# A change to a kernel

A Trainium2 kernel in raw Bass. Each change is traced through the code before it is run; then its result is given, and at the end why.

## The inputs

From the reference program:

~~~python
D_MODEL = 1024
BATCH = 1
SEQ = 256
DEPTH = 2
HEAD_DIM = 64
BRANCH_WIDTH = D_MODEL
N_BRANCH = 3
SSM_INNER = BRANCH_WIDTH
SSM_HEAD_DIM = 64
SSM_HEADS = SSM_INNER // SSM_HEAD_DIM
SSM_GROUPS = 4
SSM_HEADS_PER_GROUP = SSM_HEADS // SSM_GROUPS
SSM_STATE = 128
SSM_CONV_DIM = SSM_INNER + 2 * SSM_GROUPS * SSM_STATE
CONV_WIDTH = 4
SSD_CHUNK = 128
SWA_HEADS = BRANCH_WIDTH // HEAD_DIM
SWA_KV_HEADS = 4
SWA_GROUP = SWA_HEADS // SWA_KV_HEADS
SWA_WINDOW = 128
SWA_BLOCK = 128
FOX_HEADS = BRANCH_WIDTH // HEAD_DIM
FOX_BLOCK = 128
ROPE_THETA = 10000.0
NORM_EPS = 1e-6
IN_SIZES = (SSM_CONV_DIM, SSM_INNER, SSM_HEADS,
            SWA_HEADS * HEAD_DIM, SWA_KV_HEADS * HEAD_DIM, SWA_KV_HEADS * HEAD_DIM, BRANCH_WIDTH,
            FOX_HEADS * HEAD_DIM, FOX_HEADS * HEAD_DIM, FOX_HEADS * HEAD_DIM, FOX_HEADS, BRANCH_WIDTH,
            N_BRANCH * D_MODEL)
N_IN = sum(IN_SIZES)
DEPTH_2 = 1
MEM_LEN = 256
SSM_WIDTH = 512
SSM_GROUP = 16
SSM_STATE_2 = 64
def setup_inputs(seed=0):
    out = dict(first_inputs(seed))
    for name, value in second_inputs(seed + 1).items():
        if name != "x":
            out[name + "_2"] = value
    return out
def setup_inputs(seed=0):
    import zlib
    import numpy as np
    out = dict(_drawn_inputs(seed))
    spreads = {}
    factors = {'sinks': 3.731,
     'g_mem_2': 8.0,
     'lam_re_2': 64.0,
     'log_dt_2': 173.504,
     'c_im_2': 28.816,
     'g_q_2': 26.126,
     'g_k_2': 35.378,
     'g_qm_2': 6.594,
     'g_km_2': 7.961,
     'b_group_2': 52.976,
     'b_expert_2': 36.951,
     'lam_im_2': 8.0,
     'b_re_2': 8.0,
     'b_im_2': 8.0,
     'c_re_2': 8.0,
     'w_glu_2': 4.385,
     'g_ffn_2': 6.909}
    for name, (base, spread) in spreads.items():
        noise = np.random.default_rng([zlib.crc32(name.encode()), seed]).standard_normal(out[name].shape)
        drawn = base * np.exp(spread * noise) if base else spread * noise
        out[name] = __import__('jax').numpy.asarray(drawn.astype(out[name].dtype))
    for name, factor in factors.items():
        out[name] = (out[name] * factor).astype(out[name].dtype)
    return out
~~~

## The kernel

This version passes the check below. Parts that the changes do not touch are left out, as marked.

~~~python
from contextlib import ExitStack
import itertools
import numpy as np
import concourse.bass as bass
from concourse import mybir
F32 = mybir.dt.float32
F32R = mybir.dt.float32r
BF16 = mybir.dt.bfloat16
I32 = mybir.dt.int32
ALU = mybir.AluOpType
ACT = mybir.ActivationFunctionType
AX = mybir.AxisListType.X
ADD, SUB, MUL, MAX, MIN = ALU.add, ALU.subtract, ALU.mult, ALU.max, ALU.min
P = 128
D = 1024
S = 256
T = S // P
KD = D // P
TURNS = 0.15915494309189535
ROUND = 12582912.0
PI, HALF_PI = 3.1415925, 1.5707963267948966
TWO_PI = (6.28125, 0.0019350051879882812, 3.019916050561733e-07)
LATER, STRUCK = 1e37, -1e38
LAYERS = 2
AHEAD = 3
PK = 2
CH = 512
# ... lines 28 to 32 left out
HEADS, HD = 16, 64
KVH = 4
GROUPS, RPG = 4, 4
CONV_W = 4
U2, Q2, KVI2, QM2, GATES2 = 0, 512, 1024, 1476, 1988
N_IN2 = GATES2 + 3 * D
SG, SH, SN = 32, 16, 64
ST = SG * SN // P
TOPK = min(256, S // 4)
EXP, FF = 32, 512
NGRP, EPG = 4, 8
# ... lines 44 to 46 left out
class Lane:
    def __init__(self, sem, chained):
        self.sem, self.chained, self.queue, self.last = sem, chained, [], None
    def do(self, emit, after=()):
        after = [s for s in after if s is not None]
        if self.chained and self.last is not None:
            after.append(self.last)
        step = Step(self.sem)
        for s in after:
            s.needed = True
        self.queue.append((emit, after, step))
        self.last = step
        return step
    def count(self):
        n = 0
        for _, _, step in self.queue:
# ... lines 63 to 65 left out
    def emit(self, engine):
        seen = {}
        for emit, after, step in self.queue:
# ... lines 69 to 73 left out
            if step.needed and step.sem is self.sem:
                made.then_inc(self.sem, 1)
class Loads:
    def __init__(self, new_sem):
        self.new_sem, self.queue, self.sems = new_sem, [], {}
    def load(self, name, pairs, after=()):
        if name not in self.sems:
            self.sems[name] = [self.new_sem("dma_" + name), 0]
        entry = self.sems[name]
        after = [s for s in after if s is not None]
        for s in after:
            s.needed = True
        for out, src in pairs:
            entry[1] += 16
            self.queue.append((out, src, after, entry[0]))
        return Step(entry[0], entry[1])
    def emit(self, engine):
        seen = {}
        for out, src, after, sem in self.queue:
# ... lines 93 to 96 left out
            engine.dma_start(out, src).then_inc(sem, 16)
class Ring:
    def __init__(self, slots):
        self.slots, self.readers, self.at = slots, [[] for _ in slots], 0
        self.open = [False] * len(slots)
    def take(self):
        i = self.at % len(self.slots)
        self.at += 1
        if self.open[i]:
            raise ValueError("a slot is taken again before its last use was noted")
        self.open[i] = True
        return i, self.slots[i], self.readers[i]
    def done(self, i, steps):
        self.readers[i] = list(steps)
        self.open[i] = False
def bc(ap, n):
    return ap.unsqueeze(2).to_broadcast([ap.shape[0], ap.shape[1], n])
def build(nc, d, out):
    ctx = ExitStack()
    with ctx:
        def sb(name, cols, dt=F32):
            return ctx.enter_context(nc.sbuf_tensor(name, [P, cols], dt))
        def sem(name):
            return ctx.enter_context(nc.semaphore(name))
        pe, dve, act, pool = Lane(sem("pe"), False), Lane(sem("dve"), True), Lane(sem("act"), True), Lane(sem("pool"), True)
        sp = Loads(sem)
        consts = sb("consts", 1408)
        small_cols = sb("small_cols", d["cols"].shape[1])
# ... lines 125 to 128 left out
        R = [sb(f"r{i}", T * D) for i in range(11)]
# ... lines 130 to 133 left out
        rows = sb("rows", 320)
# ... lines 135 to 137 left out
        banks = [ctx.enter_context(nc.psum_tensor(f"bank{i}", [P, CH], F32)) for i in range(8)]
# ... lines 139 to 143 left out
        x3 = x_t[:, :].rearrange("p (t c) -> p t c", t=T)
        m3 = merged[:, :].rearrange("p (t c) -> p t c", t=T)
        hT = tuple(a[:, :].rearrange("p (k s) -> p k s", k=KD) for a in (h_hi, h_lo))
        yT = tuple(a[:, :].rearrange("p (k s) -> p k s", k=KD) for a in (y_hi, y_lo))
        wring, sring, bring = Ring(wslots), Ring(wsplit), Ring(bias_slots)
        bulk = Ring(banks[0:4])
        work = Ring(banks[4:7])
        mixed = Ring(banks[7:8])
        scr, gates = Ring(scratch[0:2]), Ring(scratch[2:4])
        cursor = [0]
        def stat(n):
            if cursor[0] + n > 1600:
                raise ValueError("statistics area is full")
            a = small[:, cursor[0]:cursor[0] + n]
            cursor[0] += n
            return a
        def now():
            return [l.last for l in (pe, dve, act, pool) if l.last is not None]
        def tok(ap):
            return ap.rearrange("p (t c) -> p t c", t=T)
        walk = [0]
        const_in = sp.load("consts", [(consts[:, 0:1408], d["consts"]), (small_cols[:, :], d["cols"])])
# ... lines 166 to 179 left out
        def sigmoid(dst, src, scale=1.0, after=()):
            a = act.do(lambda e: e.activation(dst, src, ACT.Tanh, scale=0.5 * scale), after=after)
            return dve.do(lambda e: e.tensor_scalar(dst, dst, 0.5, 0.5, MUL, ADD), after=[a])
        def log1p_exp_neg_abs(r, x, z, q, after=()):
# ... lines 184 to 194 left out
        def transposes(blocks, emit_out, after=(), width=4):
# ... lines 196 to 203 left out
        def rms_factor(src3, after=()):
            parts, ss, r, tmp = stat(2 * T), stat(T), stat(T), stat(T)
            i, squares, readers = scr.take()
            for t in range(T):
                for h in range(2):
                    s = act.do(lambda e, t=t, h=h: e.activation(squares[:, :], src3[:, t, h * CH:(h + 1) * CH], ACT.Square,
                               accum_out=parts[:, 2 * t + h:2 * t + h + 1]), after=list(after) + readers)
            scr.done(i, [s])
            dve.do(lambda e: e.tensor_reduce(ss, parts.rearrange("p (t h) -> p t h", h=2), AX, ADD), after=[s])
            return r, rsqrt(r, ss, 1.0 / D, tmp)
        def split(pair, src, after=()):
            hi, lo = pair
            a = act.do(lambda e: e.copy(hi, src), after=after)
            return [a, dve.do(lambda e: e.tensor_tensor(lo, src, hi.bitcast(F32), SUB), after=[a] + list(after))]
        def transpose_split(y3, pair, n_k, ready, free, col0=None):
# ... lines 219 to 235 left out
        def to_hT(src3, normed3, col0, after=(), dst=None, dst_free=None):
            r, s = rms_factor(src3, after)
            for t in range(T):
                s = dve.do(lambda e, t=t: e.tensor_scalar(normed3[:, t, :], src3[:, t, :], r[:, t:t + 1], None, MUL))
            return transpose_split(normed3, hT if dst is None else dst, KD, [s], hT_readers if dst is None else dst_free, col0)
        hT_readers, yT_readers = [], []
# ... lines 242 to 260 left out
        def product(out, stat_pair, mov_pair, first, last, after, shared=False):
# ... lines 262 to 265 left out
        def project(lhsT, src, rows_n, n, copy_out, after=(), bias=None, banks=None):
            k_n = rows_n // P
            banks = bulk if banks is None else banks
            out = [banks.take() for t in range(T)]
            if bias is not None:
                bi, brow, breaders = bring.take()
                b_in = sp.load(f"bias{bi}", [(brow[0:1, 0:n], bias)], after=breaders)
                for i, bank, readers in out:
                    s = pe.do(lambda e, bank=bank: e.matmul(bank[:, 0:n], ones[0:1, :], brow[0:1, 0:n],
                              start=True, stop=False), after=[b_in, const_in] + readers)
                bring.done(bi, [s])
            for k0 in range(0, k_n, PK):
                j, hi, lo, ready = piece(src[k0 * P:(k0 + PK) * P, :], n)
                for t, (i, bank, readers) in enumerate(out):
                    for k in range(PK):
                        kk = k0 + k
                        s = product(bank[:, 0:n], tuple(a[:, kk, t * P:(t + 1) * P] for a in lhsT), (hi[:, k, :], lo[:, k, :]),
                                    kk == 0 and bias is None, kk == k_n - 1, ready + readers + list(after))
                    if k0 + PK == k_n:
                        banks.done(i, copy_out(t, bank, s))
                sring.done(j, [s])
                yield
        def copy_to(dst3, c0, n):
            def f(t, bank, step):
                return [act.do(lambda e: e.copy(dst3[:, t, c0:c0 + n], bank[:, 0:n]), after=[step] + wait_for)]
# ... lines 291 to 301 left out
        def plain_to(dst3, c0, n, free, scale=None):
            def f(t, bank, step):
                if scale is None:
                    return [act.do(lambda e: e.copy(dst3[:, t, c0:c0 + n], bank[:, 0:n]), after=[step] + free)]
                return [act.do(lambda e: e.mul(dst3[:, t, c0:c0 + n], bank[:, 0:n], scale), after=[step] + free)]
            return f
# ... lines 308 to 344 left out
        def transpose_scaled(y3, yT, n_k, ready, free, col0=None):
            blocks = [y3[:, t, k * P:(k + 1) * P] for t in range(T) for k in range(n_k)]
            width = min(4, n_k)
            def copy_out(b0, n, bank, step):
                t, k = divmod(b0, n_k)
                dst = yT[:, k:k + n, t * P:(t + 1) * P]
                src = bank[:, 0:n * P].rearrange("p (k s) -> p k s", k=n)
                if col0 is None:
                    return [act.do(lambda e: e.copy(dst, src), after=[step] + free)]
                return [dve.do(lambda e: e.tensor_tensor(dst, src, bc(small_cols[:, col0 + k:col0 + k + n], P), MUL),
                               after=[step] + free)]
            transposes(blocks, copy_out, after=ready, width=width)
            return [act.last if col0 is None else dve.last]
        def attention(units, n_heads, dv, y3, v_of, ready, p_buf, pT_buf, sink=None, gated=False):
# ... lines 359 to 412 left out
            def finish(t, h0, h1, i, bank, s):
# ... lines 414 to 416 left out
                if sink is not None:
                    es = stat(n)
# ... lines 419 to 423 left out
                dst3 = dst.rearrange("p (h c) -> p h c", h=n)
# ... lines 425 to 431 left out
            a1, a2 = {}, {}
            n = len(units)
            for i in range(n + 2):
# ... lines 435 to 438 left out
                if i >= 2:
                    stage_pv(units[i - 2], *a2.pop(i - 2))
                yield 1
        def rope(dst, src, cos, sin, heads, tmp, half=HD // 2, free=()):
            def b(a):
                return a.unsqueeze(1).to_broadcast([P, heads, half])
            x1, x2 = src[:, :, 0:half], src[:, :, half:2 * half]
            t1, t2 = tmp[:, :, 0:half], tmp[:, :, half:2 * half]
            d1, d2 = dst[:, :, 0:half], dst[:, :, half:2 * half]
            dve.do(lambda e: e.tensor_tensor(t1, x2, b(sin), MUL), after=free)
            dve.do(lambda e: e.tensor_tensor(t2, x1, b(sin), MUL))
            dve.do(lambda e: e.tensor_tensor(d1, x1, b(cos), MUL))
            dve.do(lambda e: e.tensor_tensor(d2, x2, b(cos), MUL))
            dve.do(lambda e: e.tensor_tensor(d1, d1, t1, SUB))
            return dve.do(lambda e: e.tensor_tensor(d2, d2, t2, ADD))
        steps_of = []
        def together(main, side):
            if walk[0] == 0:
# ... lines 457 to 463 stand in the diff
                    next(main)
# ... lines 465 to 470 stand in the diff
            col = COLS1[l]
            base = now()
            rowp = d["rows"]
            r0 = ROWS1[l]
            row_in = sp.load("rows", [(rows[:, 0:5 * 16], rowp[:, r0:r0 + 5 * 16].to_broadcast([P, 5 * 16]))], after=base)
            dt_bias, a_log, d_skip, sinks, f_bias = (rows[:, 16 * i:16 * i + 16] for i in range(5))
            normed = tok(R[9][:, :])
            h_ready = to_hT(x3, normed, col["norm"], after=[x_in, dve.last])
            free = now()
            def seq(*sections):
                for f in sections:
                    yield from f
            def plain(c0, n, dst3, dcol, fr, scale=None):
                for o in range(0, n, CH):
                    m = min(CH, n - o)
                    yield from project(hT, w_in[:, c0 + o:c0 + o + m], D, m, plain_to(dst3, dcol + o, m, fr, scale), after=h_ready)
            def silu(c0, n, dst3, fr):
# ... lines 488 to 500 left out
            y_a, y_b, y_c = (tok(R[i][:, :]) for i in (5, 8, 3))
            def mamba():
                raw = [R[3][:, :].rearrange("p (k s) -> p k s", k=KD), R[4][:, :].rearrange("p (k s) -> p k s", k=KD)]
                conv = [R[0][:, :].rearrange("p (k s) -> p k s", k=KD), R[1][:, :].rearrange("p (k s) -> p k s", k=KD)]
                for half in range(2):
# ... lines 506 to 510 left out
                    for k in range(KD):
                        c = half * KD + k
                        u, o = raw[half][:, k, :], conv[half][:, k, :]
                        wc = [small_cols[:, col["conv"] + w * 16 + c:col["conv"] + w * 16 + c + 1] for w in range(CONV_W)]
                        bcol = small_cols[:, col["conv_b"] + c:col["conv_b"] + c + 1]
# ... lines 516 to 520 left out
                    src, e_t = R[half], R[3 + half]
# ... lines 522 to 642 left out
            def window():
# ... lines 644 to 659 left out
                ready = transpose_scaled(k_flat, kT, KVH, [dve.last], [dve.last])
# ... lines 661 to 678 left out
            def forget():
# ... lines 680 to 684 left out
                ready = transpose_scaled(ck, kT, KD, [act.last], free_b)
# ... lines 686 to 693 left out
                def scores(h, t, dst, after):
# ... lines 695 to 709 left out
                    bias_ring.done(i, [last])
                    return last
                units = [(t, h, 2, 2, scores, (t + 1) * P) for t in range(T) for q in range(0, HEADS, 4) for h in (q, q + 1)]
                yield from attention(units, HEADS, HD, y_c, lambda h, b: cv[:, b, h * HD:(h + 1) * HD],
                                     ready, [R[4][:, 0:CH], R[4][:, CH:2 * CH]], [R[4][:, 2 * CH:3 * CH], R[4][:, 3 * CH:4 * CH]], gated=True)
                y_ready["c"] = [dve.last]
                yield 1
            gb = d["rows"]
            g0 = ROWS1[l] + 80
            def mix(i, y, key, col0=None):
# ... lines 720 to 733 stand in the diff
            r0 = ROWS2["small"]
            n_small = 64 * 2 + 128 * 2 + NGRP + EXP
# ... lines 736 to 813 stand in the diff
                pass
            for _ in plain(KVI2, QM2 - KVI2, kvi, 0, start, h_ready):
                pass
            def head_norm(x_4, heads, c, gain, junk, after=()):
                ss, r, tmp = stat(heads), stat(heads), stat(heads)
                dve.do(lambda e: e.tensor_tensor(junk, x_4, x_4, MUL), after=after)
                dve.do(lambda e: e.tensor_reduce(ss, junk, AX, ADD))
                rsqrt(r, ss, 1.0 / c, tmp)
                dve.do(lambda e: e.tensor_tensor(x_4, x_4, bc(r, c), MUL))
                return dve.do(lambda e: e.tensor_tensor(x_4, x_4, gain.unsqueeze(1).to_broadcast([P, heads, c]), MUL))
            def sparse():
                dve.do(lambda e: e.tensor_scalar(g_q, g_q, HD ** -0.5, None, MUL), after=[row_in, act.last])
                rot = tok(R[7][:, :])
                tmp = R[8][:, 0:CH].rearrange("p (h c) -> p h c", h=8)
                def hv(a, h):
                    return a.rearrange("p (h c) -> p h c", h=h)
                for t in range(T):
# ... lines 831 to 833 left out
                    cs, sn = cs3[:, t, :], sn3[:, t, :]
# ... lines 835 to 842 left out
                ready = transpose_scaled(rot, aT, KD, [dve.last], [dve.last])
# ... lines 844 to 892 left out
            def memory():
                free = now()
                dve.do(lambda e: e.tensor_scalar(g_qm, g_qm, 128 ** -0.5, None, MUL), after=[act.last, kmv_ready])
                for t in range(T):
                    jv = R[8][:, 0:CH].rearrange("p (h c) -> p h c", h=4)
                    head_norm(qm3[:, t, :].rearrange("p (h c) -> p h c", h=4), 4, 128, g_qm, jv, after=free)
                    head_norm(kmv[:, t, 0:CH].rearrange("p (h c) -> p h c", h=4), 4, 128, g_km, jv)
# ... lines 900 to 903 left out
                ready = transpose_scaled(kmv[:, :, 0:CH], kT, 4, [dve.last], [])
# ... lines 905 to 907 left out
                units = [(t, h, 2, 1, scores, S) for t in range(T) for h in range(0, 4, 2)]
                yield from attention(units, 4, 128, y_m, lambda h, b: kmv[:, b, CH + h * 128:CH + (h + 1) * 128], ready,
                                     [R[9][:, 0:CH], R[9][:, CH:2 * CH]], [R[9][:, 2 * CH:3 * CH], R[9][:, 3 * CH:4 * CH]])
                ready2["mem"] = [dve.last]
                yield 1
            def ssm():
                free = now()
                uT = R[4][:, 0:D].rearrange("p (k s) -> p k s", k=4)
# ... lines 916 to 967 stand in the diff
                                   v[:, i, :], 0.0, MUL, ADD))
                    for o, x1, y1, op in ((vre, gre, gim, SUB), (vim, gim, gre, ADD)):
# ... lines 970 to 993 stand in the diff
                dve.do(lambda e: e.tensor_tensor(g1, g1, yf, MUL))
# ... lines 995 to 1002 stand in the diff
                        for kk in range(4):
                            s = pe.do(lambda e, j=j, k=k, kk=kk, bank=bank: e.matmul(bank[:, j * S:(j + 1) * S], w[:, kk, (k + j) * P:(k + j + 1) * P], ysT[:, kk, :],
                                      start=(kk == 0), stop=(kk == 3)), after=[y_ok, loaded] + readers)
                    a = sigmoid(g1[:, k * S:(k + 2) * S], bank[:, :], after=[s])
                    work.done(i, [act.last])
                ready2["ssm"] = [dve.do(lambda e: e.tensor_tensor(yf, yf, g1, MUL), after=[s, a])]
                yield 1
            ysT = R[4][:, D:2 * D].rearrange("p (k s) -> p k s", k=4)
            def mix(i, y, key, w):
                return gated_add(y, 4, w_in[:, GATES2 + i * D:GATES2 + (i + 1) * D], d[w], None, i == 1, ready2[key])
            merged_readers[:] = [pe.last]
            together(mix(1, y_dsa, "dsa", "w_up_dsa"), memory())
            together(mix(2, y_m, "mem", "w_up_mem"), ssm())
            ready2["ssm"] = split(tuple(a[:, 0:4, :] for a in yT), ysT, after=ready2["ssm"] + yT_readers)
            for _ in mix(0, None, "ssm", "w_up_ssm"):
                pass
            out_projection(d["w_out_2"])
            hT_readers[:] = [pe.last]
            h_ready = to_hT(x3, tok(R[0][:, :]), col["g_ffn"], after=[dve.last])
# ... lines 1022 to 1024 left out
            loaded = sp.load("r1", [(wr[:, :, 0:NGRP], d["w_group"].rearrange("(k p) n -> p k n", p=P)),
# ... lines 1026 to 1087 left out
            free = now()
# ... lines 1089 to 1092 left out
            def up(x):
                ai, hid, areaders = act_ring.take()
                hi_i, pair, hreaders = hid_ring.take()
                for w_name in ("w_gate", "w_up"):
                    out = [bulk.take() for _ in range(2)]
                    for k0 in range(0, KD, PK):
                        i, hi, lo, ready = piece(d[w_name][x][k0 * P:(k0 + PK) * P, :], FF)
                        for jj, (b, bank, readers) in enumerate(out):
# ... lines 1101 to 1105 left out
                            if k0 + PK == KD:
                                part = hid[:, jj * CH:(jj + 1) * CH]
# ... lines 1108 to 1114 left out
                done = split(pair, hid, after=[dve.last] + hreaders)
                act_ring.done(ai, done)
                return hi_i, tuple(a.rearrange("p (j s) -> p j s", j=4) for a in pair), done
            def down(x, hi_i, hid, ready):
                for n0 in range(0, D, CH):
                    def add(t, bank, step):
                        dst, cw = m3[:, t, n0:n0 + CH], comb3[:, t, x:x + 1]
                        if x == 0:
                            return [dve.do(lambda e: e.tensor_scalar(dst, bank[:, :], cw, None, MUL), after=[step] + free)]
                        return [dve.do(lambda e: e.scalar_tensor_tensor(dst, bank[:, :], cw, dst, MUL, ADD), after=[step])]
                    for _ in project(hid, d["w_down"][x][:, n0:n0 + CH], FF, CH, add, after=ready, banks=down_banks):
                        pass
                hid_ring.done(hi_i, [pe.last])
            down_banks = Ring(banks[4:8])
            down_banks.readers = [now() for _ in range(4)]
            pending = None
            for x in range(EXP):
                got = up(x)
                if pending is not None:
                    down(x - 1, *pending)
                pending = got
            down(EXP - 1, *pending)
            stores = []
            for t in range(T):
# ... lines 1139 to 1144 stand in the diff
        loads_mark, sem_marks = len(sp.queue), {n: e[1] for n, e in sp.sems.items()}
        for walk[0] in range(2):
            for lane, n, last in marks:
                del lane.queue[n:]
                lane.last = last
            del sp.queue[loads_mark:]
            for n, e in sp.sems.items():
                e[1] = sem_marks.get(n, 0)
            for ring in (wring, sring, bring, bulk, work, mixed, scr, gates):
                ring.at, ring.readers = 0, [[] for _ in ring.slots]
            hT_readers[:], yT_readers[:], merged_readers[:] = [], [], []
            for l in range(LAYERS):
                layer(l)
            final = second()
# ... lines 1159 to 1162 left out
        def _(e):
            sp.emit(e)
            e.wait_ge(final.sem, final.value)
        @block.tensor
        def _(e):
            pe.emit(e)
        @block.vector
        def _(e):
            dve.emit(e)
        @block.scalar
        def _(e):
            act.emit(e)
        @block.gpsimd
        def _(e):
            pool.emit(e)
def shape_constants():
# ... lines 1179 to 1187 left out
    pos = np.arange(S, dtype=np.float32)
    inv = (np.float32(10000.0) ** (-np.arange(0, HD, 2, dtype=np.float32) / np.float32(HD))).astype(np.float32)
    ang = pos[:, None] * inv[None, :]
# ... lines 1191 to 1196 left out
def kernel(**inputs):
# ... lines 1198 to 1202 left out
    cols, at = [], []
    def add(v):
        c0 = sum(x.shape[1] for x in cols)
# ... lines 1206 to 1215 left out
    rows, rat = [], []
    def addr(v):
        r0 = sum(len(x) for x in rows)
# ... lines 1219 to 1229 left out
    for part in ("re", "im"):
# ... lines 1231 to 1257 left out
~~~

## The check

Each version is built for the chip and then run in the instruction-level simulator with its race detector on. The run must end, and the outputs must be finite and agree with the reference within bounds. A version can fail by a data race, a semaphore race, a deadlock, NaN or inf, wrong values, a read of memory that it has not written, or a refusal by the build. The simulator fills memory that was never written with NaN and refuses most reads of bytes that still belong to an earlier tile.

## Change 1, to the kernel above

~~~diff
--- before.py
+++ after.py
@@ -457,7 +457,8 @@
                 steps_of.append([sum(1 for _ in main), sum(w for w in side)])
                 return
             n_main, shares = steps_of.pop(0)
-            given, due = 0, 0
+            next(main)
+            given, due = 1, 0
             for share in side:
                 due += share
                 while given < n_main and given * shares < due * n_main:
@@ -465,6 +466,91 @@
                     given += 1
             for _ in main:
                 pass
+        def prepare():
+            cursor[0] = 0
+            col = COLS2
+            start = now()
+            mem3 = tok(R[7][:, :])
+            mem_in = sp.load("r7", [(mem3[:, t, :], d["mem"][t * P:(t + 1) * P, :]) for t in range(T)], after=start)
+            memT = R[5][:, :].rearrange("p (k s) -> p k s", k=KD)
+            def sin_cos(sn, cs, x, n, tmp):
+                dve.do(lambda e: e.tensor_scalar(n, x, TURNS, ROUND, MUL, ADD))
+                dve.do(lambda e: e.tensor_scalar(n, n, ROUND, None, SUB))
+                for part in TWO_PI:
+                    dve.do(lambda e, part=part: e.scalar_tensor_tensor(x, n, -part, x, MUL, ADD))
+                dve.do(lambda e: e.tensor_scalar(x, x, PI, -PI, MIN, MAX))
+                s = act.do(lambda e: e.activation(sn, x, ACT.Sin), after=[dve.last])
+                dve.do(lambda e: e.scalar_tensor_tensor(tmp, x, -1.0, x, MUL, MAX))
+                dve.do(lambda e: e.tensor_scalar(tmp, tmp, -1.0, HALF_PI, MUL, ADD))
+                return act.do(lambda e: e.activation(cs, tmp, ACT.Sin), after=[dve.last])
+            pos_i, pos_f = R[10][:, 0:T + S].bitcast(I32), pos_rows[:, :]
+            pos_in = sp.load("pos", [(pos_i[:, 0:T], d["pos_col"]),
+                                     (pos_i[:, T:T + S], d["pos"].to_broadcast([P, S]))], after=start)
+            dve.do(lambda e: e.tensor_copy(pos_f, pos_i), after=[pos_in])
+            ang, sn2, cs2, tmp2, n2 = (stat(64) for _ in range(5))
+            inv = consts[:, 1024:1056]
+            for t in range(T):
+                dve.do(lambda e, t=t: e.tensor_scalar(ang[:, 32 * t:32 * t + 32], inv, pos_f[:, t:t + 1], None, MUL))
+            rope_ready = sin_cos(sn2, cs2, ang, n2, tmp2)
+            sn3, cs3 = sn2.rearrange("p (t f) -> p t f", t=T), cs2.rearrange("p (t f) -> p t f", t=T)
+            yield 1
+            r, s = rms_factor(mem3, [mem_in])
+            normed = tok(R[9][:, :])
+            for t in range(T):
+                s = dve.do(lambda e, t=t: e.tensor_scalar(normed[:, t, :], mem3[:, t, :], r[:, t:t + 1], None, MUL), after=start)
+            transpose_scaled(normed, memT, KD, [s], start, col["g_mem"])
+            yield 4
+            lre, lim, ldt = (small_cols[:, col[n]:col[n] + ST] for n in ("lam_re", "lam_im", "log_dt"))
+            dt5, rad, th, thn, tht, c5, s5, nr, ni, fr5, fi5, den = (stat(ST) for _ in range(12))
+            a = act.do(lambda e: e.activation(dt5, ldt, ACT.Exp), after=[const_in])
+            dve.do(lambda e: e.tensor_tensor(rad, lre, dt5, MUL), after=[a])
+            dve.do(lambda e: e.tensor_tensor(th, lim, dt5, MUL))
+            act.do(lambda e: e.activation(rad, rad, ACT.Exp), after=[dve.last])
+            sin_cos(s5, c5, th, thn, tht)
+            dve.do(lambda e: e.tensor_tensor(nr, rad, c5, MUL), after=[act.last])
+            dve.do(lambda e: e.tensor_scalar(nr, nr, -1.0, None, ADD))
+            dve.do(lambda e: e.tensor_tensor(ni, rad, s5, MUL))
+            dve.do(lambda e: e.tensor_tensor(den, lre, lre, MUL))
+            dve.do(lambda e: e.tensor_tensor(tht, lim, lim, MUL))
+            dve.do(lambda e: e.tensor_tensor(den, den, tht, ADD))
+            dve.do(lambda e: e.reciprocal(den, den))
+            for dst, a1, a2, op in ((fr5, nr, ni, ADD), (fi5, ni, nr, SUB)):
+                dve.do(lambda e, dst=dst, a1=a1: e.tensor_tensor(dst, a1, lre, MUL))
+                dve.do(lambda e, a2=a2: e.tensor_tensor(tht, a2, lim, MUL))
+                dve.do(lambda e, dst=dst, op=op: e.tensor_tensor(dst, dst, tht, op))
+                dve.do(lambda e, dst=dst: e.tensor_tensor(dst, dst, den, MUL))
+            wc, ws = [c5], [s5]
+            for j in range(7):
+                c_, s_, q_ = stat(ST), stat(ST), tht
+                pc, ps_ = wc[-1], ws[-1]
+                dve.do(lambda e, c_=c_, pc=pc: e.tensor_tensor(c_, pc, pc, MUL))
+                dve.do(lambda e, ps_=ps_: e.tensor_tensor(q_, ps_, ps_, MUL))
+                dve.do(lambda e, c_=c_: e.tensor_tensor(c_, c_, q_, SUB))
+                dve.do(lambda e, s_=s_, pc=pc, ps_=ps_: e.scalar_tensor_tensor(s_, pc, 2.0, ps_, MUL, MUL))
+                wc.append(c_)
+                ws.append(s_)
+            yield 3
+            angles_ready = dve.last
+            for half in range(2):
+                ec = R[half][:, :].rearrange("p (i s) -> p i s", i=8)
+                es = R[2 + half][:, :].rearrange("p (i s) -> p i s", i=8)
+                tm = R[6][:, 0:D].rearrange("p (i s) -> p i s", i=8)
+                pool.do(lambda e, ec=ec: e.memset(ec[:, :, 0:1], 1.0), after=start + [angles_ready])
+                pool.do(lambda e, es=es: e.memset(es[:, :, 0:1], 0.0))
+                for j in range(8):
+                    m = 1 << j
+                    c_, s_ = (bc(w[j][:, 8 * half:8 * half + 8], m) for w in (wc, ws))
+                    a_c, a_s, o_c, o_s, tt = ec[:, :, 0:m], es[:, :, 0:m], ec[:, :, m:2 * m], es[:, :, m:2 * m], tm[:, :, 0:m]
+                    for o, x1, x2, y1, y2, op in ((o_c, a_c, c_, a_s, s_, SUB), (o_s, a_c, s_, a_s, c_, ADD)):
+                        pool.do(lambda e, o=o, x1=x1, x2=x2: e.tensor_tensor(o, x1, x2, MUL))
+                        pool.do(lambda e, tt=tt, y1=y1, y2=y2: e.tensor_tensor(tt, y1, y2, MUL))
+                        pool.do(lambda e, o=o, tt=tt, op=op: e.tensor_tensor(o, o, tt, op))
+                    if j % 4 == 3:
+                        yield 1
+            prepared.update(tables=pool.last, pos=pos_f, rope=rope_ready, sn3=sn3, cs3=cs3,
+                            rad=rad, fr5=fr5, fi5=fi5)
+            yield 1
+        prepared = {}
         def layer(l):
             cursor[0] = 0
             w_in, w_proj, w_out = d["w_in"][l], d["w_proj"][l], d["w_out"][l]
@@ -720,14 +806,20 @@
                 return gated_add(y, KD, w_in[:, GATES + i * D:GATES + (i + 1) * D], w_proj[i],
                                  gb[:, g0 + i * D:g0 + (i + 1) * D], i == 0, y_ready[key], col0)
             together(seq(mix(0, y_a, "a", col["ssm_norm"]), mix(1, y_b, "b")), forget())
-            for _ in mix(2, y_c, "c"):
-                pass
+            if l < LAYERS - 1:
+                for _ in mix(2, y_c, "c"):
+                    pass
+            else:
+                together(mix(2, y_c, "c"), prepare())
+                mem_ready = split(hT, R[5][:, :].rearrange("p (k s) -> p k s", k=KD), after=now())
+                prepared.update(mem_ready=mem_ready)
             out_projection(w_out)
             hT_readers[:] = [pe.last]
         COLS1, COLS2 = d["cols_at"][0:2], d["cols_at"][2]
         ROWS1, ROWS2 = d["rows_at"][0:2], d["rows_at"][2]
         def second():
-            cursor[0] = 0
+            pos_f, sn3, cs3, rad, fr5, fi5 = (prepared[n] for n in ("pos", "sn3", "cs3", "rad", "fr5", "fi5"))
+            rope_ready = prepared["rope"]
             col = COLS2
             w_in = d["w_in_2"]
             start = now()
@@ -736,78 +828,24 @@
             row_in = sp.load("rows2", [(rows2[:, :], d["rows"][:, r0:r0 + n_small].to_broadcast([P, n_small]))])
             g_q, g_k, g_qm, g_km = rows2[:, 0:64], rows2[:, 64:128], rows2[:, 128:256], rows2[:, 256:384]
             b_grp, b_exp = rows2[:, 384:388], rows2[:, 388:420]
-            fw = R[0][:, 0:D]
-            fw_in = sp.load("r0", [(fw, d["rows"][:, ROWS2["final"]:ROWS2["final"] + D].to_broadcast([P, D]))], after=start)
-            mem3 = tok(R[2][:, :])
-            mem_in = sp.load("r2", [(mem3[:, t, :], d["mem"][t * P:(t + 1) * P, :]) for t in range(T)], after=start)
-            pos_i, pos_f = R[10][:, 0:T + S].bitcast(I32), rows[:, 0:T + S]
-            pos_in = sp.load("pos", [(pos_i[:, 0:T], d["pos_col"]),
-                                     (pos_i[:, T:T + S], d["pos"].to_broadcast([P, S]))], after=start)
+            fw = R[9][:, 0:D]
+            fw_in = sp.load("r9", [(fw, d["rows"][:, ROWS2["final"]:ROWS2["final"] + D].to_broadcast([P, D]))], after=start)
+            def plain(c0, n, dst3, dcol, fr, ready, w=None, scale=None):
+                src = w_in if w is None else w
+                for o in range(0, n, CH):
+                    m = min(CH, n - o)
+                    yield from project(hT, src[:, c0 + o:c0 + o + m], D, m, plain_to(dst3, dcol + o, m, fr, scale), after=ready)
+            kmv = tok(R[4][:, :])
+            for _ in plain(0, 2 * CH, kmv, 0, start, prepared["mem_ready"], w=d["w_mem_kv"]):
+                pass
+            kmv_ready = act.last
+            hT_readers[:] = [pe.last]
             r, s = rms_factor(x3, [dve.last])
             for t in range(T):
                 dve.do(lambda e, t=t: e.scalar_tensor_tensor(x3[:, t, :], x3[:, t, :], r[:, t:t + 1], fw, MUL, MUL), after=[fw_in])
             x_ready = dve.last
-            def plain(c0, n, dst3, dcol, fr, ready, w=None, scale=None):
-                src = w_in if w is None else w
-                lhs = hT if w is None else mhT
-                for o in range(0, n, CH):
-                    m = min(CH, n - o)
-                    yield from project(lhs, src[:, c0 + o:c0 + o + m], D, m, plain_to(dst3, dcol + o, m, fr, scale), after=ready)
-            mhT = yT
-            normed = tok(R[1][:, :])
-            mem_ready = to_hT(mem3, normed, col["g_mem"], after=[mem_in], dst=mhT, dst_free=start)
-            kmv = tok(R[4][:, :])
-            for _ in plain(0, 2 * CH, kmv, 0, start, mem_ready, w=d["w_mem_kv"]):
-                pass
-            kmv_ready = act.last
-            yT_readers[:] = [pe.last]
-            h_ready = to_hT(x3, normed, col["g_mix"], after=[x_ready, pe.last])
-            def sin_cos(sn, cs, x, n, tmp):
-                dve.do(lambda e: e.tensor_scalar(n, x, TURNS, ROUND, MUL, ADD))
-                dve.do(lambda e: e.tensor_scalar(n, n, ROUND, None, SUB))
-                for part in TWO_PI:
-                    dve.do(lambda e, part=part: e.scalar_tensor_tensor(x, n, -part, x, MUL, ADD))
-                dve.do(lambda e: e.tensor_scalar(x, x, PI, -PI, MIN, MAX))
-                s = act.do(lambda e: e.activation(sn, x, ACT.Sin), after=[dve.last])
-                dve.do(lambda e: e.scalar_tensor_tensor(tmp, x, -1.0, x, MUL, MAX))
-                dve.do(lambda e: e.tensor_scalar(tmp, tmp, -1.0, HALF_PI, MUL, ADD))
-                return act.do(lambda e: e.activation(cs, tmp, ACT.Sin), after=[dve.last])
-            dve.do(lambda e: e.tensor_copy(pos_f, pos_i), after=[pos_in])
-            ang, sn2, cs2, tmp2, n2 = (stat(64) for _ in range(5))
-            inv = consts[:, 1024:1056]
-            for t in range(T):
-                dve.do(lambda e, t=t: e.tensor_scalar(ang[:, 32 * t:32 * t + 32], inv, pos_f[:, t:t + 1], None, MUL))
-            rope_ready = sin_cos(sn2, cs2, ang, n2, tmp2)
-            sn3, cs3 = sn2.rearrange("p (t f) -> p t f", t=T), cs2.rearrange("p (t f) -> p t f", t=T)
-            lre, lim, ldt = (small_cols[:, col[n]:col[n] + ST] for n in ("lam_re", "lam_im", "log_dt"))
-            dt5, rad, th, thn, tht, c5, s5, nr, ni, fr5, fi5, den = (stat(ST) for _ in range(12))
-            a = act.do(lambda e: e.activation(dt5, ldt, ACT.Exp), after=[const_in])
-            dve.do(lambda e: e.tensor_tensor(rad, lre, dt5, MUL), after=[a])
-            dve.do(lambda e: e.tensor_tensor(th, lim, dt5, MUL))
-            act.do(lambda e: e.activation(rad, rad, ACT.Exp), after=[dve.last])
-            sin_cos(s5, c5, th, thn, tht)
-            dve.do(lambda e: e.tensor_tensor(nr, rad, c5, MUL), after=[act.last])
-            dve.do(lambda e: e.tensor_scalar(nr, nr, -1.0, None, ADD))
-            dve.do(lambda e: e.tensor_tensor(ni, rad, s5, MUL))
-            dve.do(lambda e: e.tensor_tensor(den, lre, lre, MUL))
-            dve.do(lambda e: e.tensor_tensor(tht, lim, lim, MUL))
-            dve.do(lambda e: e.tensor_tensor(den, den, tht, ADD))
-            dve.do(lambda e: e.reciprocal(den, den))
-            for dst, a1, a2, op in ((fr5, nr, ni, ADD), (fi5, ni, nr, SUB)):
-                dve.do(lambda e, dst=dst, a1=a1: e.tensor_tensor(dst, a1, lre, MUL))
-                dve.do(lambda e, a2=a2: e.tensor_tensor(tht, a2, lim, MUL))
-                dve.do(lambda e, dst=dst, op=op: e.tensor_tensor(dst, dst, tht, op))
-                dve.do(lambda e, dst=dst: e.tensor_tensor(dst, dst, den, MUL))
-            wc, ws = [c5], [s5]
-            for j in range(7):
-                c_, s_, q_ = stat(ST), stat(ST), tht
-                pc, ps_ = wc[-1], ws[-1]
-                dve.do(lambda e, c_=c_, pc=pc: e.tensor_tensor(c_, pc, pc, MUL))
-                dve.do(lambda e, ps_=ps_: e.tensor_tensor(q_, ps_, ps_, MUL))
-                dve.do(lambda e, c_=c_: e.tensor_tensor(c_, c_, q_, SUB))
-                dve.do(lambda e, s_=s_, pc=pc, ps_=ps_: e.scalar_tensor_tensor(s_, pc, 2.0, ps_, MUL, MUL))
-                wc.append(c_)
-                ws.append(s_)
+            normed = tok(R[10][:, :])
+            h_ready = to_hT(x3, normed, col["g_mix"], after=[x_ready])
             u3, q3 = tok(R[5][:, 0:D]), tok(R[5][:, D:2 * D])
             kvi, qm3 = tok(R[6][:, 0:D]), tok(R[6][:, D:2 * D])
             for _ in plain(Q2, CH, q3, 0, start, h_ready):
@@ -916,52 +954,56 @@
                 ysT = R[4][:, D:2 * D].rearrange("p (k s) -> p k s", k=4)
                 u_ready = transpose_scaled(u3, uT, 4, [act.last], free)
                 yield 1
-                for half in range(2):
-                    ec = R[half][:, :].rearrange("p (i s) -> p i s", i=8)
-                    es = R[2 + half][:, :].rearrange("p (i s) -> p i s", i=8)
-                    tm = R[9][:, 0:D].rearrange("p (i s) -> p i s", i=8)
-                    dve.do(lambda e, ec=ec: e.memset(ec[:, :, 0:1], 1.0), after=free)
-                    dve.do(lambda e, es=es: e.memset(es[:, :, 0:1], 0.0))
-                    for j in range(8):
-                        m = 1 << j
-                        c_, s_ = (bc(w[j][:, 8 * half:8 * half + 8], m) for w in (wc, ws))
-                        a_c, a_s, o_c, o_s, tt = ec[:, :, 0:m], es[:, :, 0:m], ec[:, :, m:2 * m], es[:, :, m:2 * m], tm[:, :, 0:m]
-                        for o, x1, x2, y1, y2, op in ((o_c, a_c, c_, a_s, s_, SUB), (o_s, a_c, s_, a_s, c_, ADD)):
-                            dve.do(lambda e, o=o, x1=x1, x2=x2: e.tensor_tensor(o, x1, x2, MUL))
-                            dve.do(lambda e, tt=tt, y1=y1, y2=y2: e.tensor_tensor(tt, y1, y2, MUL))
-                            dve.do(lambda e, o=o, tt=tt, op=op: e.tensor_tensor(o, o, tt, op))
-                        if j % 4 == 3:
-                            yield 1
-                def quarter(k):
-                    bcol, ccol = R[9][:, 0:2 * CH], R[9][:, 2 * CH:4 * CH]
-                    bcm = [bcol[:, j * CH:(j + 1) * CH].rearrange("p (i c) -> p i c", i=4) for j in range(2)]
-                    ccm = [ccol[:, j * CH:(j + 1) * CH].rearrange("p (i c) -> p i c", i=4) for j in range(2)]
-                    loaded = sp.load("r9", [(v, d[n][:, 4 * k:4 * k + 4, :]) for v, n in zip(bcm + ccm, ("b_re", "b_im", "c_re", "c_im"))], after=now())
+                bc_at, v_at = [R[9], R[7]], [(R[5][:, 0:D], R[5][:, D:2 * D]), (R[10][:, 0:D], R[10][:, D:2 * D])]
+                gre, gim = (R[6][:, j * D:(j + 1) * D].rearrange("p (i s) -> p i s", i=4) for j in range(2))
+                tmp = R[8][:, 0:D].rearrange("p (i s) -> p i s", i=4)
+                tmc = R[8][:, D:2 * D].rearrange("p (a i c) -> p a i c", a=2, i=4)
+                ssm_banks = Ring(banks[4:8])
+                ssm_banks.readers = [now() for _ in range(4)]
+                bcm, ccm, bc_loaded, c_ready, states, grown = {}, {}, {}, {}, {}, {}
+                def fetch_quarter(k):
+                    at = bc_at[k % 2]
+                    parts = [at[:, j * CH:(j + 1) * CH].rearrange("p (i c) -> p i c", i=4) for j in range(4)]
+                    bcm[k], ccm[k] = parts[0:2], parts[2:4]
+                    loaded = sp.load(f"r{9 - 2 * (k % 2)}", [(v, d[n][:, 4 * k:4 * k + 4, :]) for v, n in
+                                     zip(parts, ("b_re", "b_im", "c_re", "c_im"))], after=now())
+                    bc_loaded[k] = loaded
+                    f_r, f_i = (bc(a[:, 4 * k:4 * k + 4], P) for a in (fr5, fi5))
+                    c0, c1 = ccm[k]
+                    pool.do(lambda e: e.tensor_tensor(tmc[:, 0, :, :], c0, f_i, MUL), after=[loaded] + free)
+                    pool.do(lambda e: e.tensor_tensor(tmc[:, 1, :, :], c1, f_i, MUL))
+                    pool.do(lambda e: e.tensor_tensor(c0, c0, f_r, MUL))
+                    pool.do(lambda e: e.tensor_tensor(c1, c1, f_r, MUL))
+                    pool.do(lambda e: e.tensor_tensor(c0, c0, tmc[:, 1, :, :], SUB))
+                    pool.do(lambda e: e.tensor_tensor(c1, c1, tmc[:, 0, :, :], ADD))
+                    c_ready[k] = pool.do(lambda e: e.tensor_scalar(c1, c1, -1.0, None, MUL))
+                def angle(k):
                     half, i0 = k // 2, 4 * (k % 2)
-                    ec = R[half][:, :].rearrange("p (i s) -> p i s", i=8)[:, i0:i0 + 4, :]
-                    es = R[2 + half][:, :].rearrange("p (i s) -> p i s", i=8)[:, i0:i0 + 4, :]
-                    q4 = [R[5][:, 0:D], R[5][:, D:2 * D], R[6][:, 0:D], R[6][:, D:2 * D]]
-                    vre, vim, gre, gim = (a.rearrange("p (i s) -> p i s", i=4) for a in q4)
-                    tmp = R[8][:, 0:D].rearrange("p (i s) -> p i s", i=4)
-                    tmc = R[8][:, D:2 * D].rearrange("p (a i c) -> p a i c", a=2, i=4)
-                    free_q = now()
-                    for j2 in range(2):
-                        got = []
-                        for w in range(2):
-                            i, bank, readers = work.take()
-                            for j in range(2):
-                                s = pe.do(lambda e, w=w, j=j, j2=j2, bank=bank, k=k: e.matmul(bank[:, j * S:(j + 1) * S], bcm[w][:, 2 * j2 + j, :], uT[:, k, :],
-                                          start=True, stop=True), after=[loaded] + u_ready + readers)
-                            got.append((i, bank, s))
-                        bre, bim = (g[1][:, :].rearrange("p (i s) -> p i s", i=2) for g in got)
-                        sl = slice(2 * j2, 2 * j2 + 2)
-                        for o, x1, y1, op in ((vre, bre, bim, ADD), (vim, bim, bre, SUB)):
-                            dve.do(lambda e, o=o, x1=x1, sl=sl: e.tensor_tensor(o[:, sl, :], x1, ec[:, sl, :], MUL), after=[got[0][2], got[1][2]] + free_q)
-                            dve.do(lambda e, y1=y1, sl=sl: e.tensor_tensor(tmp[:, sl, :], y1, es[:, sl, :], MUL))
-                            dve.do(lambda e, o=o, sl=sl, op=op: e.tensor_tensor(o[:, sl, :], o[:, sl, :], tmp[:, sl, :], op))
-                        for i, _, _ in got:
-                            work.done(i, [dve.last])
-                    yield 1
+                    return (R[half + o][:, :].rearrange("p (i s) -> p i s", i=8)[:, i0:i0 + 4, :] for o in (0, 2))
+                def inputs(k, j2):
+                    got = []
+                    for w in range(2):
+                        i, bank, readers = ssm_banks.take()
+                        for j in range(2):
+                            s = pe.do(lambda e, j=j, w=w, bank=bank: e.matmul(bank[:, j * S:(j + 1) * S], bcm[k][w][:, 2 * j2 + j, :], uT[:, k, :],
+                                      start=True, stop=True), after=[bc_loaded[k]] + u_ready + readers)
+                        got.append((i, bank, s))
+                    return got
+                def turned(k, j2, got, readers):
+                    ec, es = angle(k)
+                    vre, vim = (a.rearrange("p (i s) -> p i s", i=4) for a in v_at[k % 2])
+                    bre, bim = (g[1][:, :].rearrange("p (i s) -> p i s", i=2) for g in got)
+                    sl = slice(2 * j2, 2 * j2 + 2)
+                    for o, x1, y1, op in ((vre, bre, bim, ADD), (vim, bim, bre, SUB)):
+                        dve.do(lambda e, o=o, x1=x1: e.tensor_tensor(o[:, sl, :], x1, ec[:, sl, :], MUL),
+                               after=[got[0][2], got[1][2], prepared["tables"]] + readers)
+                        dve.do(lambda e, y1=y1: e.tensor_tensor(tmp[:, sl, :], y1, es[:, sl, :], MUL))
+                        dve.do(lambda e, o=o, op=op: e.tensor_tensor(o[:, sl, :], o[:, sl, :], tmp[:, sl, :], op))
+                    for i, _, _ in got:
+                        ssm_banks.done(i, [dve.last])
+                def grow(k):
+                    ec, es = angle(k)
+                    vre, vim = (a.rearrange("p (i s) -> p i s", i=4) for a in v_at[k % 2])
                     for v, g in ((vre, gre), (vim, gim)):
                         for i in range(4):
                             dve.do(lambda e, v=v, g=g, i=i: e.tensor_tensor_scan(g[:, i, :], rad[:, 4 * k + i:4 * k + i + 1].to_broadcast([P, S]),
@@ -970,24 +1012,46 @@
                         dve.do(lambda e, o=o, x1=x1: e.tensor_tensor(o, x1, ec, MUL))
                         dve.do(lambda e, y1=y1: e.tensor_tensor(tmp, y1, es, MUL))
                         dve.do(lambda e, o=o, op=op: e.tensor_tensor(o, o, tmp, op))
-                    f_r, f_i = (bc(a[:, 4 * k:4 * k + 4], P) for a in (fr5, fi5))
-                    dve.do(lambda e: e.tensor_tensor(tmc[:, 0, :, :], ccm[0], f_i, MUL), after=[loaded])
-                    dve.do(lambda e: e.tensor_tensor(tmc[:, 1, :, :], ccm[1], f_i, MUL))
-                    dve.do(lambda e: e.tensor_tensor(ccm[0], ccm[0], f_r, MUL))
-                    dve.do(lambda e: e.tensor_tensor(ccm[1], ccm[1], f_r, MUL))
-                    dve.do(lambda e: e.tensor_tensor(ccm[0], ccm[0], tmc[:, 1, :, :], SUB))
-                    dve.do(lambda e: e.scalar_tensor_tensor(ccm[1], ccm[1], -1.0, tmc[:, 0, :, :], MUL, SUB))
-                    i, bank, readers = work.take()
+                    states[k], grown[k] = (vre, vim), dve.last
+                def outputs(k):
+                    i, bank, readers = ssm_banks.take()
                     for j in range(4):
-                        for w, h in enumerate((vre, vim)):
-                            s = pe.do(lambda e, j=j, w=w, h=h, bank=bank: e.matmul(bank[:, 0:S], ccm[w][:, j, :], h[:, j, :],
-                                      start=(j == 0 and w == 0), stop=(j == 3 and w == 1)), after=[dve.last] + readers)
+                        for w, h in enumerate(states[k]):
+                            s = pe.do(lambda e, j=j, w=w, h=h: e.matmul(bank[:, 0:S], ccm[k][w][:, j, :], h[:, j, :],
+                                      start=(j == 0 and w == 0), stop=(j == 3 and w == 1)), after=[grown[k], c_ready[k]] + readers)
+                    return i, bank, s
+                def collect(k, i, bank, s):
                     dcol = small_cols[:, col["d_skip"] + k:col["d_skip"] + k + 1]
-                    s = dve.do(lambda e, k=k, bank=bank, dcol=dcol: e.scalar_tensor_tensor(ysT[:, k, :], uT[:, k, :], dcol, bank[:, 0:S], MUL, ADD), after=[s])
-                    work.done(i, [s])
-                    yield 1
-                for k in range(4):
-                    yield from quarter(k)
+                    s = dve.do(lambda e: e.scalar_tensor_tensor(ysT[:, k, :], uT[:, k, :], dcol, bank[:, 0:S], MUL, ADD), after=[s])
+                    ssm_banks.done(i, [s])
+                fetch_quarter(0)
+                fetch_quarter(1)
+                v_free = [free, now()]
+                out_k = None
+                for k in range(5):
+                    if k < 4:
+                        got = inputs(k, 0)
+                    if k:
+                        out_k = outputs(k - 1)
+                        after_c = [out_k[2]]
+                    if k < 4:
+                        turned(k, 0, got, v_free[k % 2])
+                    if k:
+                        collect(k - 1, *out_k)
+                        v_free[(k - 1) % 2] = after_c
+                        if k + 1 < 4:
+                            fetch_quarter(k + 1)
+                    if k < 4:
+                        turned(k, 1, inputs(k, 1), v_free[k % 2])
+                        yield 1
+                        grow(k)
+                        yield 2
+                    if k == 1:
+                        w = R[0][:, :].rearrange("p (k n) -> p k n", k=4)
+                        loaded = sp.load("r0", [(w, d["w_glu"].rearrange("(k p) n -> p k n", p=P))], after=now())
+                work.readers = [now() for _ in work.slots]
+                mixed.readers = [now()]
+                yield 1
                 yf, g1 = R[4][:, D:2 * D], R[8][:, 0:D]
                 dve.do(lambda e: e.tensor_tensor(g1, yf, yf, MUL))
                 dve.do(lambda e: e.tensor_scalar(g1, g1, 0.044715, 1.0, MUL, ADD))
@@ -995,8 +1059,6 @@
                 a = sigmoid(g1, g1, 2.0 * (2.0 / np.pi) ** 0.5, after=[dve.last])
                 dve.do(lambda e: e.tensor_tensor(yf, yf, g1, MUL), after=[a])
                 y_ok = dve.last
-                w = R[0][:, :].rearrange("p (k n) -> p k n", k=4)
-                loaded = sp.load("r0", [(w, d["w_glu"].rearrange("(k p) n -> p k n", p=P))], after=now())
                 for k in range(0, 4, 2):
                     i, bank, readers = work.take()
                     for j in range(2):
@@ -1139,6 +1201,7 @@
                 s = dve.do(lambda e, t=t: e.tensor_tensor(x3[:, t, :], x3[:, t, :], m3[:, t, :], ADD))
                 stores.append((out[t * P:(t + 1) * P, :], x3[:, t, :]))
             return sp.load("out", stores, after=[s])
+        pos_rows = sb("positions", T + S)
         rows2 = sb("rows2", 64 * 2 + 128 * 2 + NGRP + EXP)
         selmask = sb("selected_mask", T * S, BF16)
         marks = [(lane, len(lane.queue), lane.last) for lane in (pe, dve, act, pool)]
~~~

### Trace

1. Hunks, in order.
 - `together`: `next(main)` now runs before the side, and `given` starts at 1.
 - `prepare()`: new generator. It loads memory into R7, writes positions to `pos_rows`, rope angles and SSM coefficients to the statistics area, normalises into R9, transposes into R5, and builds tables on gpsimd in R0..R3 with R6 as temporary.
 - `layer`: the last layer pairs `mix(2, y_c, "c")` with `prepare()`, then splits R5 into `hT`.
 - `second`: no cursor reset, `fw` in R9, K/V projection from `hT`, `normed` in R10. The old setup is removed.
 - `ssm`: quarters pipelined through R9/R7, R5/R10, R6 and R8, banks 4..7, semaphores `dma_r9`, `dma_r7`, `dma_r0`. C scaling moves to gpsimd.
 - The glu weight load moves into the k loop. A new buffer `pos_rows` has 258 fp32.

2. Does the new start of `together` break the count? Walk 0 records `sum(1 for _ in main)`. Walk 1 takes one trip, then continues only while `given < n_main`. `mix` yields at every pair of weight rows, so the first trip exists. `steps_of` gains one entry in walk 0, and walk 1 pops one more, in the same order.

3. `prepare` writes R3 for half 1 (`R[2 + half]`), while `y_c` is R3. Can the tables destroy an operand? The side starts after `next(main)`, so `start = now()` includes whatever the first trip of `mix` issued. The body of `gated_add` is left out. `mix(0, None, "ssm", ...)` shows that it needs `y` only to fill `yT`; that this fill precedes its first yield cannot be read. Given that, the first memset, `after=start + [angles_ready]`, orders the overwrite, and later gpsimd steps are chained by semaphore (`Lane(sem("pool"), True)`). The Trainium skill's GPSIMD page demands a wait where a Pool instruction reads partitions that a different core wrote in the preceding Pool instruction; the chain supplies a wait between these Pool steps in any case.

4. Other targets of `prepare`: the R7 load has `after=start`; R9 is written with `after=start`; R5 evacuations have `free=start`; the R10 position load has `after=start`. R6 is touched only by gpsimd behind the memset. `y_a` in R5 and `y_b` in R8 belong to finished mixes. All old readers are inside `start`.

5. `cursor[0] = 0` in the middle of layer 1: who still reads the old statistics? The first new writes, to `ang`, follow on the vector lane the copy that waits `pos_in`, and that load waits `start`. Nothing printed makes the remaining trips of `mix(2)` take statistics. `prepare` takes 320 + 10 + 192 + 224 = 746 columns before any inside `rsqrt`. `second` no longer resets, so these survive. The same vectors were allocated in `second` before, so the 1600 limit moves little.

6. Is the table arithmetic right? At j = 0, m = 1 fills column 1; at j = 3, columns 8..15; at j = 7, columns 128..255. `wc` has eight entries: `c5` plus seven. Operations match the removed lines, only on gpsimd, with all operands in SBUF. `prepared["tables"]` is the last gpsimd step.

7. `mem_ready = split(hT, R[5]..., after=now())`. `hT` is still read by gate matmuls of `mix(2)`. `now()` includes `pe.last`, and the skill's TensorE page states that matmuls complete in program order. R5's evacuations are in `dve.last`. Does `out_projection` overwrite `hT` before K/V is formed? Its body is left out; nothing printed shows such a write. In `second`, K/V reads `hT` with `mem_ready`, then `hT_readers[:] = [pe.last]` guards the rewrite by `to_hT`.

8. R9 for `fw`: loaded after `start`, read by vector steps after `fw_in`. R10 for `normed`: the position copy was an earlier step on the chained vector lane. R0..R3 must now survive until `ssm`. The visible R uses of `sparse` and `memory` are R4..R9; parts of `sparse` are left out, so this is unseen rather than shown broken.

9. New names: `pos_f`, `sn3`, `cs3`, `rad`, `fr5`, `fi5`, `rope_ready` all come from `prepared`, filled before `second()` in each walk. `wc`, `ws` are used only inside `prepare`. `COLS2`, `ROWS2` and `pos_rows` are bound before `layer` is called in the walks.

10. `ssm` start: u3 lies in R5 and `v_free[0] = free` predates its transposes. Is the first write to R5 unordered with them? `turned(0, 0)` waits `got[..][2]`, matmuls issued after the transposes and after `u_ready`; in-order PE completion covers the reads. R10 uses `v_free[1] = now()`, taken later.

11. Bank slots, numbered 0..3 for banks 4..7. k=0: inputs 0,1, closed; inputs 2,3, closed. k=1: inputs 0,1; output 2; close all; inputs 3,0, closed. k=2: inputs 1,2; output 3; then 0,1. k=3: inputs 2,3; output 0; then 1,2. k=4: output 3. No open slot is retaken. Initial readers are `now()`; afterwards `work.readers` and `mixed.readers` are set to `now()`. Would the main mix use banks 4..7 between side steps? Its `project` default is `bulk`, banks 0..3, and y transposes, if in the first trip, precede `ssm_banks.readers`. No printed line contradicts this.

12. Data slots: `fetch_quarter(2)` at k=1 overwrites R9 with `after=now()`, following `outputs(0)` and both inputs of quarter 0. `fetch_quarter(3)` at k=2 overwrites R7 after `outputs(1)`. R5 is rewritten at k=2 with `v_free[0]` from `outputs(0)`; R10 at k=3 with `outputs(1)`. R6 and the temporary are vector-only here; the `tmc` half of R8 is gpsimd-only.

13. Semaphores: could two loads on `dma_r9` overlap? `fw_in` was awaited by vector steps inside `now()`; quarter 0 was awaited by PE before quarter 2 is issued. `dma_r7`: `mem_in` was awaited by scalar, quarter 1 by PE. The four DMAs of one load share a counter, and the wait is for their full sum. No intermediate value is used.

14. C algebra: the new c1 is -(c1·f_r + c0·f_i), as before; c0 is c0·f_r - c1·f_i. `outputs` waits `grown[k]` and `c_ready[k]`. Deferred lambdas capture function-local `k`, `sl`, `bank`, `ec`; loop values are bound as defaults. The late `w`, `loaded` of `ssm` are separate from locals in `inputs` and `fetch_quarter`.

15. Glu weights go to R0 after `grow(1)`; quarters 2 and 3 use R1 and R3. `now()` holds the last read of R0. The matmuls wait `loaded`.

16. Space grows by 1032 bytes; the total cannot be formed from printed lines.

17. Weighing: no printed line gives a fault. The riskiest access is the table write over R3, closed by `next(main)` with `after=start` if `yT` is filled in the first trip. Remaining doubt is a hidden use of R0..R3 by `sparse`, or of `hT` by `out_projection`, which would give wrong values. The forecast is a pass.

Verdict before the run: it passes the check (chance of passing: 73 in 100).

### Result

The version passed the check.

## Why change 1 passed

A near version failed with a data race:

~~~text
PsumBankConflict: PSUM bank conflict (core 0): DVE READ(bank4) and the earlier PE WRITE(bank4) both use PSUM bank 4, partitions 0-31, and nothing orders them: the earlier instruction is PE instruction #5394 and engine DVE is only synchronized with PE instructions through #5384.
Prior Instruction I-8500 :  PE Matmult out=[dt.float32@bank4_set+256:[[512, 128], [1, 256]]] in=[dt.float32@r4_set+256:[[2048, 128], [1, 256]], dt.float32@r7_set+896:[[2048, 128], [1, 128]]] start_tensor_calc=True stop_tensor_calc=True tile_size=(128, 128) tile_position=(0, 0)  update:S[pe]++1
[cut]
~~~

From that version to this one:

~~~diff
--- before.py
+++ after.py
@@ -986,5 +986,5 @@
                         i, bank, readers = ssm_banks.take()
                         for j in range(2):
-                            s = pe.do(lambda e, j=j: e.matmul(bank[:, j * S:(j + 1) * S], bcm[k][w][:, 2 * j2 + j, :], uT[:, k, :],
+                            s = pe.do(lambda e, j=j, w=w, bank=bank: e.matmul(bank[:, j * S:(j + 1) * S], bcm[k][w][:, 2 * j2 + j, :], uT[:, k, :],
                                       start=True, stop=True), after=[bc_loaded[k]] + u_ready + readers)
                         got.append((i, bank, s))
@@ -1050,4 +1050,6 @@
                         w = R[0][:, :].rearrange("p (k n) -> p k n", k=4)
                         loaded = sp.load("r0", [(w, d["w_glu"].rearrange("(k p) n -> p k n", p=P))], after=now())
+                work.readers = [now() for _ in work.slots]
+                mixed.readers = [now()]
                 yield 1
                 yf, g1 = R[4][:, D:2 * D], R[8][:, 0:D]
~~~

The fragile place is the matmul in `inputs`. `Lane.do` queues lambdas that run only at `emit`, after the loop over `w` has ended. The defaults `w=w, bank=bank` fix each matmul's operand and bank.

The near version bound only `j`, so all four matmuls of a call used `w` = 1 and the bank taken last, while their waits still came from the slot taken in their own trip. In `inputs(1, 1)` the slots are 3 and 0, banks 7 and 4. The `w` = 0 pair therefore wrote bank 4 with only bank 7's readers in its waits, while `turned(1, 0)` could still be reading bank 4.

The message fits. `r7_set+896` is `b_im`, block 3, and `r4_set+256` is `uT[:, 1, :]`. After the matmul that `turned(1, 0)` waits for, likely #5384, come eight of `outputs(0)` and two of `inputs(1, 1)`. That gives #5394, likely the `w` = 0, `j` = 1 matmul, which this version sends to bank 7.

The rule that decides is Python's late binding in the code. The PSUM page supplies the need to order two engines on one bank and quadrant. The added `work.readers` and `mixed.readers` lines are not named by the message, and their separate effect is not run.

The trace in hindsight. The forecast was right. Step 11 counted the slots correctly, including "inputs 3,0" at `k` = 1, and step 14 closed the capture risk with "loop values are bound as defaults". That closure was general: it named neither the lambda in `inputs` nor the fact that banks and waits part without `bank=bank`. Step 17 ranked the R3 table write as riskiest instead. Steps 3, 7, 8 and 11 rested in part on left-out bodies (`gated_add`, `out_projection`, `sparse`, the transposes). The pass settles those doubts for the simulator's check; nothing was run on a chip.

To carry over. When a deferred-emission kernel moves matmuls into a helper with a loop, check that every loop variable used in the lambda, the bank above all, is bound at queue time, so that the bank written is the one whose readers are in the waits.
